# A change to a kernel

A Trainium2 kernel in Tile. Each change is traced through the code before it is run; then its result is given, and at the end why.

## The inputs

From the reference program:

~~~python
D_MODEL = 1024
BATCH = 1
SEQ = 512
DEPTH = 4
N_MIXERS = 3
N_MLA_LAYERS = (DEPTH + 2) // 3
N_SWA_LAYERS = (DEPTH + 1) // 3
N_FOX_LAYERS = DEPTH // 3
BLOCK = 128
NEG_INF = -1e30
RMS_EPS = 1e-6
LN_EPS = 1e-5
DEEPNORM_ALPHA = (2 * DEPTH) ** 0.25
DEEPNORM_BETA = (8 * DEPTH) ** -0.25
MLA_HEADS = 16
MLA_NOPE_DIM = 64
MLA_ROPE_DIM = 32
MLA_V_DIM = 64
MLA_Q_RANK = 384
MLA_KV_RANK = 256
ROPE_THETA = 10000.0
MLA_WIDTH = MLA_HEADS * MLA_V_DIM
MLA_IN = MLA_Q_RANK + MLA_KV_RANK + MLA_ROPE_DIM + MLA_WIDTH
SWA_Q_HEADS = 16
SWA_KV_HEADS = 4
SWA_GROUP = SWA_Q_HEADS // SWA_KV_HEADS
SWA_HEAD_DIM = 64
WINDOW = 128
SWA_WIDTH = SWA_Q_HEADS * SWA_HEAD_DIM
SWA_KV_WIDTH = SWA_KV_HEADS * SWA_HEAD_DIM
SWA_IN = 2 * SWA_WIDTH + 2 * SWA_KV_WIDTH
FOX_HEADS = 16
FOX_HEAD_DIM = 64
FOX_WIDTH = FOX_HEADS * FOX_HEAD_DIM
FOX_IN = 4 * FOX_WIDTH + FOX_HEADS
kernel_name = "hybrid_mla_swa_fox_deepnorm"
_drawn_inputs = setup_inputs
def setup_inputs(seed: int = 0) -> dict:
    key = jax.random.key(seed)
    ks = jax.random.split(key, 16)
    def nrm(k, shape, scale):
        return jax.random.normal(k, shape, jnp.float32) * scale
    return {
        "x": nrm(ks[0], (BATCH, SEQ, D_MODEL), 1.0),
        "ln_g": 1.0 + nrm(ks[1], (DEPTH, D_MODEL), 0.02),
        "ln_b": nrm(ks[2], (DEPTH, D_MODEL), 0.02),
        "mla_w_in": nrm(ks[3], (N_MLA_LAYERS, D_MODEL, MLA_IN), D_MODEL ** -0.5),
        "mla_q_norm": 1.0 + nrm(ks[4], (N_MLA_LAYERS, MLA_Q_RANK), 0.02),
        "mla_w_q_up": nrm(ks[5], (N_MLA_LAYERS, MLA_Q_RANK, MLA_HEADS * (MLA_NOPE_DIM + MLA_ROPE_DIM)), MLA_Q_RANK ** -0.5),
        "mla_kv_norm": 1.0 + nrm(ks[6], (N_MLA_LAYERS, MLA_KV_RANK), 0.02),
        "mla_w_kv_up": nrm(ks[7], (N_MLA_LAYERS, MLA_KV_RANK, MLA_HEADS * (MLA_NOPE_DIM + MLA_V_DIM)), MLA_KV_RANK ** -0.5),
        "mla_w_out": nrm(ks[8], (N_MLA_LAYERS, MLA_WIDTH, D_MODEL), DEEPNORM_BETA * MLA_WIDTH ** -0.5),
        "swa_w_in": nrm(ks[9], (N_SWA_LAYERS, D_MODEL, SWA_IN), D_MODEL ** -0.5),
        "swa_sinks": nrm(ks[10], (N_SWA_LAYERS, SWA_Q_HEADS), 0.5),
        "swa_w_out": nrm(ks[11], (N_SWA_LAYERS, SWA_WIDTH, D_MODEL), DEEPNORM_BETA * SWA_WIDTH ** -0.5),
        "fox_w_in": nrm(ks[12], (N_FOX_LAYERS, D_MODEL, FOX_IN), D_MODEL ** -0.5),
        "fox_b_f": jax.random.uniform(ks[13], (N_FOX_LAYERS, FOX_HEADS), jnp.float32, 1.0, 4.0),
        "fox_w_out": nrm(ks[14], (N_FOX_LAYERS, FOX_WIDTH, D_MODEL), DEEPNORM_BETA * FOX_WIDTH ** -0.5),
    }
def setup_inputs(seed=0):
    import zlib
    import numpy as np
    out = dict(_drawn_inputs(seed))
    spreads = {}
    factors = {'mla_q_norm': 8.0, 'mla_kv_norm': 8.0, 'swa_sinks': 8.0, 'fox_b_f': 2.877}
    for name, (base, spread) in spreads.items():
        noise = np.random.default_rng([zlib.crc32(name.encode()), seed]).standard_normal(out[name].shape)
        drawn = base * np.exp(spread * noise) if base else spread * noise
        out[name] = jnp.asarray(drawn.astype(out[name].dtype))
    for name, factor in factors.items():
        out[name] = (out[name] * factor).astype(out[name].dtype)
    return out
~~~

## The kernel

This version passes the check below. Parts that the changes do not touch are left out, as marked.

~~~python
import math
from contextlib import ExitStack
from itertools import chain, islice
import numpy as np
import concourse.bass as bass
import concourse.tile as tile
from concourse import mybir
from concourse._compat import with_exitstack
from concourse.masks import make_identity
F32 = mybir.dt.float32
F32R = mybir.dt.float32r
AF = mybir.ActivationFunctionType
ALU = mybir.AluOpType
PSUM = bass.MemoryType.PSUM
DRAM = bass.MemoryType.DRAM
D = 1024
S = 512
NT = S // 128
DEPTH = 4
H = 16
NP = H // 2
ALPHA = float((2 * DEPTH) ** 0.25)
LN_EPS = 1e-5
RMS_EPS = 1e-6
QR, KR = 384, 256
NEG = 1e30
DVE_LO = "O"
SUB = 1024
FOX_FIRST = (("K", 0), ("Q", 0), ("G", 0), ("K", 1), ("Q", 1), ("G", 1))
FOX_REST = (("Q", 2), ("K", 2), ("V", 1), ("Q", 3), ("K", 3), ("G", 2), ("Q", 4), ("K", 4), ("V", 2), ("G", 3), ("Q", 5), ("K", 5),
            ("G", 4), ("Q", 6), ("K", 6), ("G", 5), ("V", 3), ("Q", 7), ("K", 7), ("G", 6), ("G", 7))
def layer_units(kind):
    u = []
    if kind == 0:
        for t in range(3):
            u += [("T", t, 0, SUB), ("T", t, 1, SUB)]
        def V(qd):
            return [("V", qd, 0, 512)]
# ... lines 39 to 45 left out
    elif kind == 1:
        u += [("V", 0, 0, SUB), ("V", 0, 1, SUB), ("K", 0, 0, SUB), ("K", 1, 0, SUB), ("Q", 0, 0, SUB), ("G", 0, 0, SUB),
              ("Q", 1, 0, SUB)]
        for p in range(NP - 1):
            u.append(("G", p + 1, 0, SUB))
            if p + 2 < NP:
                u.append(("Q", p + 2, 0, SUB))
    else:
        u += [("V", 0, 0, SUB), ("V", 0, 1, SUB), ("F", 0, 0, SUB)]
        for n, a in FOX_FIRST + FOX_REST:
            u += [(n, a, 0, SUB), (n, a, 1, SUB)] if n == "V" else [(n, a, 0, SUB)]
    for t in range(2):
        u += [("O", t, s, SUB) for s in range(4)]
    return u
def all_units():
    out = []
    off = 0
    for layer in range(DEPTH):
        for (n, a, b, c) in layer_units(layer % 3):
            out.append(((layer, n, a, b), off, c))
            off += 128 * c
    return out, off
def pack_weights(inp):
    units, total = all_units()
    flat = np.zeros((total,), np.float32)
    def kblk(w, lo=0, hi=None):
        k = w.shape[0] // 128
        return w.reshape(k, 128, w.shape[1])[lo:hi].transpose(1, 0, 2).reshape(128, -1)
    for (layer, n, a, b), off, c in units:
        kind, j = layer % 3, layer // 3
        if kind == 0:
            w_in, w_out = inp["mla_w_in"][j], inp["mla_w_out"][j]
            if n == "T":
                ro = QR + KR
                kr = w_in[:, ro:ro + 32]
                ks = np.concatenate([kr[:, 16:], kr[:, :16]], 1)
                w = np.concatenate([w_in[:, :ro], kr, kr, ks, ks], 1)[:, a * 256:(a + 1) * 256]
                v = kblk(w, 4 * b, 4 * b + 4)
            elif n == "QK":
                wq = inp["mla_w_q_up"][j]
                wk = inp["mla_w_kv_up"][j].reshape(KR, H, 128)[:, 2 * a:2 * a + 2, :64].reshape(KR, 128)
                parts = []
                for h in (2 * a, 2 * a + 1):
                    wh = wq[:, h * 96:(h + 1) * 96]
                    nope, r1, r2 = wh[:, :64], wh[:, 64:80], wh[:, 80:96]
                    cols = [nope, r1, r2, r2, r1] if h % 2 == 0 else [r1, r2, r2, r1, nope]
                    parts.append(kblk(np.concatenate(cols, 1)))
                v = np.concatenate(parts + [kblk(wk)], 1)
            elif n == "V":
                wv = inp["mla_w_kv_up"][j].reshape(KR, H, 128)[:, 4 * a:4 * a + 4, 64:].reshape(KR, 256)
                v = kblk(wv)
            elif n == "G":
                g0 = QR + KR + 32
                v = kblk(w_in[:, g0 + a * 128:g0 + (a + 1) * 128])
        elif kind == 1:
# ... lines 101 to 103 left out
            elif n in ("K", "Q", "G"):
                g0 = {"Q": 0, "K": 1024, "G": 1536}[n]
                v = kblk(w_in[:, g0 + a * 128:g0 + (a + 1) * 128])
        else:
            w_in, w_out = inp["fox_w_in"][j], inp["fox_w_out"][j]
            if n == "V":
# ... lines 110 to 117 left out
def shape_consts():
    mask = np.zeros((128, S), np.float32)
    r = np.arange(128)
    mask[:, S - 128:] = np.where(r[None, :] <= r[:, None], 0.0, NEG)
    inv = (np.float32(10000.0) ** (-np.arange(0, 32, 2, dtype=np.float32) / np.float32(32))).astype(np.float32)
    ang = np.arange(S, dtype=np.float32)[:, None] * inv[None, :]
    cos, sin = np.cos(ang).astype(np.float32), np.sin(ang).astype(np.float32)
    c0 = -(96.0 ** -0.5)
# ... lines 126 to 131 left out
    slopes = 2.0 ** (-8.0 * np.arange(1, H + 1, dtype=np.float32) / H)
    dist = (r[:, None] + 128 - np.arange(256)[None, :]).astype(np.float32)
    ok = (dist >= 0) & (dist < 128)
    ali = np.where(ok[None], slopes[:, None, None].astype(np.float32) * dist[None], NEG).astype(np.float32)
    return {
        "mask": mask,
# ... lines 138 to 141 left out
class Net:
    def __init__(self, ctx, tc, t):
        self.tc, self.nc, self.t = tc, tc.nc, t
        nc = self.nc
        pool = lambda name, bufs, **k: ctx.enter_context(tc.tile_pool(name=name, bufs=bufs, **k))
# ... lines 147 to 154 left out
        self.p_p = pool("p", 2)
        self.p_g = pool("g", 4)
        self.p_o = pool("o", 2)
        self.p_hc = pool("hc", 1)
        self.p_cq = pool("cq", 1)
        self.p_s = pool("s", 6)
        self.p_st = pool("st", 2)
        self.ps_p = pool("ps_p", 3, space=PSUM)
# ... lines 163 to 165 left out
        self.dram = pool("dr", 1, space=DRAM)
        units, _ = all_units()
        self.units = units
        self.index = {u[0]: i for i, u in enumerate(units)}
        self.split_done = 0
        self.raw_done = 0
        self.raw, self.wh = {}, {}
        self.n = 0
        self.layer = 0
        self.tail_of = 0
        self.pending = []
        self.x_dram = self.dram.tile([NT, 128, D], F32, tag="xd", name="xd")
        self.c_dram = self.dram.tile([H, S], F32, tag="cd", name="cd")
        self.ident = self.const.tile([128, 128], F32, tag="ident", name="ident")
        make_identity(nc, self.ident)
        self.half = self.const.tile([128, 8], F32, tag="half", name="half")
        nc.vector.memset(self.half[:], -0.5)
    def nm(self, s):
        self.n += 1
        return f"{s}_{self.n}"
    def load_consts(self):
        nc, t = self.nc, self.t
        self.mask = self.const.tile([128, S], F32, tag="mask", name="mask")
        nc.sync.dma_start(self.mask[:], t["mask"])
        self.cs = self.const.tile([128, 2, S], F32, tag="cs", name="cs")
        nc.sync.dma_start(self.cs[:], t["cs"])
        self.gain = self.const.tile([128, 2, 5], F32, tag="gain", name="gain")
        nc.sync.dma_start(self.gain[:], t["gain"])
        self.sink = self.const.tile([128, H], F32, tag="sink", name="sink")
        nc.sync.dma_start(self.sink[:], t["sinks"][0:1, :].to_broadcast([128, H]))
        self.nsink = self.const.tile([128, H], F32, tag="nsink", name="nsink")
        nc.vector.tensor_scalar(self.nsink[:], self.sink[:], -1.0, None, op0=ALU.mult)
        self.bf = self.const.tile([H, 1], F32, tag="bf", name="bf")
        nc.sync.dma_start(self.bf[:], t["bf"])
    def _raw(self, i):
        while self.raw_done <= i and self.raw_done < len(self.units):
            k = self.raw_done
            _, off, c = self.units[k]
            r = self.p_wr.tile([128, SUB], F32, tag="wr", name=self.nm("wr"))
            self.nc.sync.dma_start(r[:, :c], self.t["w"][off:off + 128 * c].rearrange("(p n) -> p n", p=128))
            self.raw[k] = r
            self.raw_done += 1
    def _wtile(self, k):
        layer, name, a, b = self.units[k][0]
        if layer and name in "TV" and a == 0:
            pool, tag = ((self.p_qk, "qk"), (self.p_pt, "PT"))[b]
        elif name == "O" and a == 1 and b < 2:
            if b == 0:
                self.cq_w = self.p_cq.tile([128, 4, SUB], F32R, tag="cq", name=self.nm("wo"))
            return [self.cq_w[:, 2 * b + i, :] for i in range(2)]
        else:
            pool, tag = self.p_wh, "wh"
        return [pool.tile([128, SUB], F32R, tag=tag, name=self.nm("w")) for _ in range(2)]
    def _split(self, i):
        nc = self.nc
        while self.split_done <= i and self.split_done < len(self.units):
            k = self.split_done
            u = self.units[k][0]
            if u[0] > self.layer or (u[1] == "O" and u[2] == 1 and u[0] >= self.tail_of):
                return
            c = self.units[k][2]
            self._raw(k)
            w = self._wtile(k)
            r = self.raw.pop(k)
            nc.scalar.copy(w[0][:, :c], r[:, :c])
            eng = nc.vector if self.units[k][0][1] in DVE_LO else nc.gpsimd
            for a in range(0, c, 512):
                b = min(a + 512, c)
                eng.tensor_tensor(w[1][:, a:b], r[:, a:b], w[0][:, a:b].bitcast(F32), op=ALU.subtract)
            self.wh[k] = w
            self.split_done += 1
            self._raw(k + 2)
    def W(self, *key):
        i = self.index[key]
        self._split(i + 3)
        return self.wh[i]
    def mm(self, out, l, r, start, stop):
        self.nc.tensor.matmul(out, l, r, start=start, stop=stop)
    def lo(self, out, src, hi, eng=None):
        (eng or self.nc.vector).tensor_tensor(out, src, hi.bitcast(F32), op=ALU.subtract)
    def bank(self):
        return self.ps_p.tile([128, 512], F32, tag="pp", name=self.nm("pp"))
    def tproj_steps(self, w, off, nk, xh, xl, done, per=4):
        seq = [(0, 0, k) for k in range(nk)] + [(0, 1, k) for k in range(nk)] + [(1, 0, k) for k in range(nk)]
        w = w()
        ps = self.bank()
        for i, (wi, xi, k) in enumerate(seq):
            self.mm(ps[:], w[wi][:, off + k * 128:off + (k + 1) * 128], (xl if xi else xh)(k), i == 0, i == len(seq) - 1)
            if i % per == per - 1 and i + 1 < len(seq):
                yield
        done(ps)
        yield
    def xproj(self, key, done):
        return self.tproj_steps(lambda: self.W(*key), 0, 8, self.xh, self.xl, done)
    def run(self, *gens):
        for g in gens:
            for _ in g:
                pass
    def tokproj_steps(self, out, ws, n, lhs, tb, ks, start, stop, per=8):
        seq = [(k, a, b) for k in ks for (a, b) in ((0, 0), (1, 0), (0, 1))]
        for i, (k, a, b) in enumerate(seq):
            w, off = ws(k)
            self.mm(out, lhs(k, a, tb), w[b][:, off:off + n], start and i == 0, stop and i == len(seq) - 1)
            if i % per == per - 1:
                yield
    def x_transposes(self, xt, tb):
        nc = self.nc
        for g in range(2):
            ps = self.ps_t.tile([128, 512], F32, tag="pt", name=self.nm("pxt"))
# ... lines 275 to 279 left out
            hi = self.xT[:, 0, 4 * g:4 * g + 4, tb * 128:(tb + 1) * 128]
            lo = self.xT[:, 1, 4 * g:4 * g + 4, tb * 128:(tb + 1) * 128]
            nc.scalar.copy(hi, src)
            self.lo(lo, src, hi)
    def xh(self, k):
        return self.xT[:, 0, k, :]
    def xl(self, k):
        return self.xT[:, 1, k, :]
    def xblk(self, k, a, tb):
        return self.xT[:, a, k, tb * 128:(tb + 1) * 128]
    def gate_fin(self, ps):
        nc = self.nc
        g = self.p_g.tile([128, S], F32, tag="g", name=self.nm("g"))
        nc.scalar.activation(g[:], ps[:], AF.Tanh, scale=0.5)
        nc.vector.scalar_tensor_tensor(g[:], in0=g[:], scalar=1.0, in1=ps[:], op0=ALU.add, op1=ALU.mult)
        return g
    def gate(self, key, store, p):
        def done(ps):
            store[p] = self.gate_fin(ps)
        return self.xproj(key, done)
    def v_fin(self, v2, ps, tb):
        nc = self.nc
        src = ps.rearrange("p (h d) -> p h d", d=64)
        nc.scalar.activation(v2[:, tb, :, 0:64], src, AF.Copy, scale=0.5)
        nc.vector.scalar_tensor_tensor(v2[:, tb, :, 64:128], in0=src, scalar=0.5, in1=v2[:, tb, :, 0:64].bitcast(F32),
                                       op0=ALU.mult, op1=ALU.subtract)
    def vproj(self, keys, nk, lhs, store, qd, tbs=range(NT)):
        per = 4 if len(keys) == 2 else nk
        ps = None
        for tb in tbs:
            if tb == NT - 1:
                self.flush()
            ws = [self.W(*k) for k in keys]
            if qd not in store:
                store[qd] = self.p_vo.tile([128, NT, 4, 128], F32R, tag="vo", name=self.nm("v"))
            if tb % 2 == 0:
                ps = self.bank()
            out = ps[:, tb % 2 * 256:tb % 2 * 256 + 256]
            yield from self.tokproj_steps(out, lambda k: (ws[k // per], (k % per) * 256), 256, lhs, tb, range(nk), True, True,
                                            8 if nk == 8 else 6)
            self.v_fin(store[qd], out, tb)
        yield
    def softmax_tail(self, Ps, m, sums, h, sink=None):
        nc = self.nc
        if sink is not None:
            nc.vector.tensor_scalar(m[:], m[:], self.nsink[:, h:h + 1], None, op0=ALU.min)
        for v, c in Ps:
            nc.scalar.activation(v, v, AF.Exp, bias=m[:, c:c + 1], scale=-1.0, accum_out=sums[:, c:c + 1])
        if sink is not None:
            es = self.p_s.tile([128, NT], F32, tag="es", name=self.nm("es"))
            nc.scalar.activation(es[:], m[:], AF.Exp, bias=self.sink[:, h:h + 1], scale=1.0)
            nc.vector.tensor_tensor(sums[:], sums[:], es[:], op=ALU.add)
        rs = self.p_s.tile([128, NT], F32, tag="rs", name=self.nm("rs"))
# ... lines 333 to 338 left out
    def ptile(self, qb):
        return self.p_p.tile([128, 128 * (qb + 1)], F32, tag=f"P{qb}", name=self.nm("P"))
    def attn_s(self, h, st):
        env = {}
        def step(qb):
            if qb == 0:
                env["passes"] = st["passes"](h)
                env["bias"] = st["bias"](h)
                env["m"] = self.p_s.tile([128, NT], F32, tag="m", name=self.nm("m"))
                env["P"] = []
            n = 128 * (qb + 1)
            ps = self.ps_s.tile([128, 512], F32, tag="ss", name=self.nm("ss"))
            for i, (q, k) in enumerate(env["passes"]):
                self.mm(ps[:, :n], q[:, qb * 128:(qb + 1) * 128], k[:, :n], i == 0, i == len(env["passes"]) - 1)
            P = self.ptile(qb)
            env["bias"](qb, ps, P, env["m"])
            env["P"].append((P[:, :n], qb))
            if qb == NT - 1:
                sums = self.p_s.tile([128, NT], F32, tag="sm", name=self.nm("sm"))
# ... lines 358 to 360 left out
    CAUSAL_BANKS = ((0,), (1,), (2, 3))
    def pt_evac(self, ps, n):
        nc = self.nc
        pt = self.p_pt.tile([128, 2, 512], F32R, tag="PT", name=self.nm("PT"))
        nc.scalar.copy(pt[:, 0, :n], ps[:, :n])
        self.lo(pt[:, 1, :n], ps[:, :n], pt[:, 0, :n])
        return pt
    def attn_t(self, h, st):
        nc = self.nc
        def step(kbs):
            Ps = [v for v, _ in st["P"][h]]
            ps = self.ps_t.tile([128, 512], F32, tag="pt", name=self.nm("ptt"))
            c, locs = 0, []
            for kb in kbs:
                locs.append((kb, c))
                for qb in range(kb, NT):
                    nc.tensor.transpose(ps[:, c:c + 128], Ps[qb][:, kb * 128:(kb + 1) * 128], self.ident[:])
                    c += 128
            pt = self.pt_evac(ps, c)
            for kb, c0 in locs:
                st["PT"].setdefault(h, []).append((pt, c0, kb * 128, (NT - kb) * 128, kb))
        return [lambda k=k: step(k) for k in self.CAUSAL_BANKS]
    def attn_pv(self, h, st):
        nc = self.nc
        v2 = st["v2"](h)
        o_ps = self.ps_o.tile([128, 512], F32, tag="oo", name=self.nm("oo"))
        items = st["PT"].pop(h)
        nmm = 2 * len(items)
        i = 0
        for pt, c0, q0, n, kb in items:
            for a in range(2):
                self.mm(o_ps[:, q0:q0 + n], v2(kb), pt[:, a, c0:c0 + n], st["start"](kb) and a == 0, i == nmm - 1)
                i += 1
        p, odd = divmod(h, 2)
        if not odd:
            st["o"] = self.p_o.tile([128, S], F32, tag="o", name=self.nm("o"))
        o = st["o"]
        hc = self.p_hc.tile([128, S], F32, tag="hc", name=self.nm("hc"))
        a, b = (slice(64, 128), slice(0, 64)) if odd else (slice(0, 64), slice(64, 128))
        nc.scalar.copy(hc[a, :], o_ps[b, :])
        nc.vector.tensor_tensor(o[a, :], o_ps[a, :], hc[a, :], op=ALU.add)
        if odd:
            g = st["gate"].pop(p)
            if p % 2 == 0:
                st["oT"].append(self.p_vo.tile([128, 2, 2, S], F32R, tag="vo", name=self.nm("oT")))
            oT = st["oT"][-1]
            nc.gpsimd.tensor_tensor(o[:], o[:], g[:], op=ALU.mult)
            nc.scalar.copy(oT[:, p % 2, 0, :], o[:])
            self.lo(oT[:, p % 2, 1, :], o[:], oT[:, p % 2, 0, :], nc.gpsimd)
    def out_begin(self, layer, st):
        st["acc"] = {}
        st["stat"] = self.p_st.tile([128, NT, 2, 6], F32, tag="stat", name=self.nm("stat"))
        def steps():
            self.load_residual(layer, st)
            for tb in range(3):
                yield from self.out_mm(layer, st, 0, tb, list(range(6)), False)
            for tb in range(3):
                yield from self.out_mm(layer, st, 0, tb, [6], False)
            yield from self.out_mm(layer, st, 0, 3, list(range(7)), False)
            yield from self.out_mm(layer, st, 1, 0, list(range(6)), False)
        st["of"] = steps()
    def out_part(self, layer, st, n):
        if "of" not in st:
            self.out_begin(layer, st)
        yield from islice(st["of"], n)
    def out_mm(self, layer, st, half, tb, ks, stop):
        if (half, tb) not in st["acc"]:
            if (half, tb) in ((0, 3), (1, 0)):
                st["acc"][(half, tb)] = self.ps_s.tile([128, 512], F32, tag="ss", name=self.nm("po"))
            else:
                st["acc"][(half, tb)] = self.bank()
        out = st["acc"][(half, tb)][:]
        oT = st["oT"]
        return self.tokproj_steps(out, lambda k: (self.W(layer, "O", half, k // 2), (k % 2) * 512), 512,
                                  lambda k, a, b: oT[k // 2][:, k % 2, a, b * 128:(b + 1) * 128], tb, ks, ks[0] == 0, stop, 3)
    def out_res(self, layer, st, half, tb, out):
        nc = self.nc
        r = st["r"][tb][:, half * 512:(half + 1) * 512]
        nc.vector.scalar_tensor_tensor(r, in0=r, scalar=ALPHA, in1=out, op0=ALU.mult, op1=ALU.add)
        nc.vector.bn_stats(st["stat"][:, tb, half, :], r)
    def load_residual(self, layer, st):
        nc = self.nc
        st["r"] = []
        for tb in range(NT):
            r = self.p_kk.tile([128, D], F32, tag="kk", name=self.nm("r"))
            src = self.t["x"][tb * 128:(tb + 1) * 128, :] if layer == 0 else self.x_dram[tb]
            nc.sync.dma_start(r[:], src)
            st["r"].append(r)
    def load_gb(self, layer, st):
        nc = self.nc
        gb = []
        for n in ("ln_g", "ln_b"):
            for c in range(0, D, 512):
                r = self.ptile(3) if n == "ln_g" else self.p_o.tile([128, 512], F32, tag="o", name=self.nm(n))
                nc.sync.dma_start(r[:], self.t[n][layer:layer + 1, c:c + 512].to_broadcast([128, 512]))
                gb.append(r)
        st["gb"] = gb
    def layernorm(self, layer, st, tb):
        nc = self.nc
        r = st["r"][tb]
        mv = self.p_s.tile([128, 2], F32, tag="mv", name=self.nm("mv"))
        rstd = self.p_s.tile([128, 1], F32, tag="ve", name=self.nm("ve"))
        with self.tc.high_priority():
            nc.vector.bn_aggr(mv[:], st["stat"][:, tb].rearrange("p a b -> p (a b)"))
            nc.vector.tensor_scalar(rstd[:], mv[:, 1:2], LN_EPS, None, op0=ALU.add)
            nc.gpsimd.tensor_tensor(rstd[:], rstd[:], self.half[:, 0:1], op=ALU.pow)
        halves = [r[:, c * 512:(c + 1) * 512] for c in range(2)]
        for c, v in enumerate(halves):
            nc.vector.scalar_tensor_tensor(v, in0=v, scalar=mv[:, 0:1], in1=st["gb"][c][:], op0=ALU.subtract, op1=ALU.mult)
        for c, v in enumerate(halves):
            nc.vector.scalar_tensor_tensor(v, in0=v, scalar=rstd[:], in1=st["gb"][2 + c][:], op0=ALU.mult, op1=ALU.add)
        dst = self.t["out"][tb * 128:(tb + 1) * 128, :] if layer == DEPTH - 1 else self.x_dram[tb]
        nc.sync.dma_start(dst, r[:])
    def run_heads(self, layer, st, fills):
        st["P"], st["PT"], st["oT"] = {}, {}, []
        for f in st["s_fn"](0, st):
            f()
        for h in range(H - 2):
            sn, tn = st["s_fn"](h + 1, st), st["t_fn"](h, st)
            slots = [sn[:2], sn[2:3], sn[3:]] + [[t] for t in tn] + [[], [lambda: self.attn_pv(h, st)]]
            gens, total = fills[h]
            n, done = len(slots), 0
            gen = chain.from_iterable(gens)
            for i, sl in enumerate(slots):
                for f in sl:
                    f()
                want = (total * (i + 1) + n - 1) // n
                while done < want:
                    next(gen, None)
                    done += 1
            self.run(gen)
        with self.tc.manual_schedule(engines={mybir.EngineType.PE}):
            self.tail(layer, st)
    def tail(self, layer, st):
        h = H - 2
        self.tail_of = layer + 1
        sn, tn, tl = st["s_fn"](h + 1, st), st["t_fn"](h, st), st["t_fn"](h + 1, st)
        f = lambda n: [lambda: self.run(self.out_part(layer, st, n))]
        seq = sn[:2] + tn[:1] + sn[2:3] + tn[1:2] + sn[3:] + tn[2:] + f(4) + [lambda: self.attn_pv(h, st)] + f(6)
        seq += tl[:1] + f(1) + tl[1:] + f(3) + [lambda: self.attn_pv(h + 1, st)] + f(99)
        for s in seq:
            s()
        self.finish(layer, st)
    def finish(self, layer, st):
# ... lines 505 to 507 left out
        self.layer = layer + 1
        for tb in range(NT):
            self.run(self.out_mm(layer, st, 0, tb, [7], True))
            self.out_res(layer, st, 0, tb, st["acc"][(0, tb)][:])
        if not last:
            self.new_xT()
        for tb in range(NT):
            self.run(self.out_mm(layer, st, 1, tb, list(range(8)) if tb else [6, 7], True))
            self.out_res(layer, st, 1, tb, st["acc"][(1, tb)][:])
            self.layernorm(layer, st, tb)
            if tb and not last:
                self.x_transposes(st["r"][tb - 1], tb - 1)
        if not last:
            self.pending.append(lambda: self.x_transposes(st["r"][NT - 1], NT - 1))
    def flush(self):
        while self.pending:
            self.pending.pop(0)()
    def new_xT(self):
        self.xT = self.p_xT.tile([128, 2, 8, S], F32R, tag="xT", name=self.nm("xT"))
    def mla(self, layer):
        nc = self.nc
        j = layer // 3
        st = {"gate": {}, "outs": None}
        krt = self.p_g.tile([128, NT, 2, 64], F32, tag="g", name=self.nm("krt"))
        nc.sync.dma_start(krt[:], self.t["krt"])
        cqk = [self.p_kk.tile([128, 1024], F32, tag="kk", name=self.nm("cqk")) for _ in range(NT)]
        ssq = self.p_s.tile([128, 4, NT], F32, tag="ssq", name=self.nm("ssq"))
        pieces = {0: [(0, 256, 0)], 1: [(0, 128, 1), (128, 128, 2)], 2: [(0, 128, 3)]}
        for t in range(3):
            ws = [self.W(layer, "T", t, 0), self.W(layer, "T", t, 1)]
            for tp in range(2):
                ps = self.bank()
                for i in range(2):
                    tb = 2 * tp + i
                    if tb == NT - 1:
                        self.flush()
                    out = ps[:, i * 256:(i + 1) * 256]
                    self.run(self.tokproj_steps(out, lambda k: (ws[k // 4], (k % 4) * 256), 256, self.xblk, tb, range(8), True, True))
                    nc.vector.tensor_copy(cqk[tb][:, t * 256:(t + 1) * 256], out)
                    for o, n, c in pieces[t]:
                        jk = self.p_hc.tile([128, S], F32, tag="hc", name=self.nm("jk"))
                        nc.scalar.activation(jk[:, :n], out[:, o:o + n], AF.Square, accum_out=ssq[:, c, tb:tb + 1])
        rr = self.p_s.tile([128, NT, 2], F32, tag="rr", name=self.nm("rr"))
        for tb in range(NT):
            for a, n in ((0, QR), (1, KR)):
                v = rr[:, tb, a:a + 1]
                nc.vector.tensor_tensor(v, ssq[:, 2 * a, tb:tb + 1], ssq[:, 2 * a + 1, tb:tb + 1], op=ALU.add)
                nc.vector.tensor_scalar(v, v, 1.0 / n, RMS_EPS, op0=ALU.mult, op1=ALU.add)
            with self.tc.high_priority():
                nc.gpsimd.tensor_tensor(rr[:, tb, :], rr[:, tb, :], self.half[:, :2], op=ALU.pow)
            x = cqk[tb]
            nc.vector.tensor_scalar(x[:, :QR], x[:, :QR], rr[:, tb, 0:1], None, op0=ALU.mult)
            nc.vector.tensor_scalar(x[:, QR:QR + KR], x[:, QR:QR + KR], rr[:, tb, 1:2], None, op0=ALU.mult)
            a, b = x[:, 640:704], x[:, 704:768]
            nc.vector.tensor_tensor(a, a, krt[:, tb, 0, :], op=ALU.mult)
            nc.vector.tensor_tensor(b, b, krt[:, tb, 1, :], op=ALU.mult)
            nc.vector.tensor_tensor(a, a, b, op=ALU.add)
        for p in range(2):
            self.run(self.gate((layer, "G", p, 0), st["gate"], p))
        cT = self.p_cq.tile([128, 2, 5, S], F32R, tag="cq", name=self.nm("cT"))
        for c in range(5):
            ps = self.ps_t.tile([128, 512], F32, tag="pt", name=self.nm("pc"))
            for tb in range(NT):
                nc.tensor.transpose(ps[:, tb * 128:(tb + 1) * 128], cqk[tb][:, c * 128:(c + 1) * 128], self.ident[:])
            g = self.gain[:, j, c:c + 1]
            nc.scalar.activation(cT[:, 0, c, :], ps[:], AF.Copy, scale=g)
            nc.vector.scalar_tensor_tensor(cT[:, 1, c, :], in0=ps[:], scalar=g, in1=cT[:, 0, c, :].bitcast(F32),
                                           op0=ALU.mult, op1=ALU.subtract)
        ps = self.ps_t.tile([128, 512], F32, tag="pt", name=self.nm("pkr"))
        for tb in range(NT):
            nc.tensor.transpose(ps[:64, tb * 128:(tb + 1) * 128], cqk[tb][:, 640:704], self.ident[:])
        kt = [[self.p_kk.tile([128, 2, S], F32R, tag="kk", name=self.nm("kt")) for _ in range(2)] for _ in range(2)]
        for odd in range(2):
            rows = slice(0, 64) if odd else slice(64, 128)
            for b in range(2):
                nc.scalar.copy(kt[odd][b][rows, 0, :], ps[:64, :])
                nc.vector.tensor_copy(kt[odd][b][rows, 1, :], ps[:64, :])
        krh = self.p_g.tile([128, S], F32, tag="g", name=self.nm("krh"))
        nc.vector.tensor_tensor(krh[:64, :], ps[:64, :], kt[1][0][0:64, 0, :].bitcast(F32), op=ALU.subtract)
        for odd in range(2):
            rows = slice(0, 64) if odd else slice(64, 128)
            for b in range(2):
                nc.vector.tensor_copy(kt[odd][b][rows, 1, :], krh[:64, :])
        cqh, cql = (lambda k: cT[:, 0, k, :]), (lambda k: cT[:, 1, k, :])
        ckh, ckl = (lambda k: cT[:, 0, 3 + k, :]), (lambda k: cT[:, 1, 3 + k, :])
        qt = {}
        def kproj(p):
            def done(ps):
                for odd in range(2):
                    rows = slice(64, 128) if odd else slice(0, 64)
                    t = kt[odd][p % 2]
                    nc.scalar.copy(t[rows, 0, :], ps[rows, :])
                    self.lo(t[rows, 1, :], ps[rows, :], t[rows, 0, :])
            return self.tproj_steps(lambda: self.W(layer, "QK", p, 0), 768, 2, ckh, ckl, done, 3)
        def qproj(h):
            p, odd = divmod(h, 2)
            def done(ps):
                nc.vector.tensor_tensor(ps[:], ps[:], self.cs[:, odd, :], op=ALU.mult)
                t = self.p_qk.tile([128, 2, S], F32R, tag="qk", name=self.nm("q"))
                nc.scalar.copy(t[:, 0, :], ps[:])
                self.lo(t[:, 1, :], ps[:], t[:, 0, :])
                qt[h] = t
            return self.tproj_steps(lambda: self.W(layer, "QK", p, 0), 384 * odd, 3, cqh, cql, done, 3)
        def passes(h):
            p, odd = divmod(h, 2)
            q, k = qt.pop(h), kt[odd][p % 2]
            return [(q[:, 0, :], k[:, 0, :]), (q[:, 0, :], k[:, 1, :]), (q[:, 1, :], k[:, 0, :])]
        def bias(h):
            def f(qb, ps, P, m):
                n = 128 * (qb + 1)
                nc.vector.tensor_tensor_reduce(out=P[:, :n], in0=ps[:, :n], in1=self.mask[:, S - n:], scale=1.0, scalar=3e38,
                                               op0=ALU.add, op1=ALU.min, accum_out=m[:, qb:qb + 1])
            return f
        vs = {}
        vlhs = lambda k, a, tb: cT[:, a, 3 + k, tb * 128:(tb + 1) * 128]
        vp = lambda qd, tbs=range(NT): self.vproj([(layer, "V", qd, 0)], 2, vlhs, vs, qd, tbs)
        gp = lambda p: self.gate((layer, "G", p, 0), st["gate"], p)
        st.update(passes=passes, bias=bias, start=lambda kb: kb == 0, s_fn=self.attn_s, t_fn=self.attn_t,
                  v2=lambda h: (lambda kb: vs[h // 4][:, kb, h % 4, :]))
        self.run(kproj(0), qproj(0), qproj(1), vp(0))
        fills = []
        op = lambda n: self.out_part(layer, st, n)
        for p in range(NP - 1):
            g = gp(p + 2) if p + 2 < NP else iter(())
            fills.append(([kproj(p + 1), qproj(2 * p + 2), islice(g, 3)], 8))
            fills.append(([qproj(2 * p + 3)] + ([vp((p + 1) // 2)] if p % 2 else []) + [g], 11 if p % 2 else 6))
        fills[12] = (fills[12][0] + [op(4)], 9)
        fills[13] = (fills[13][0] + [op(6)], 9)
        self.run_heads(layer, st, fills)
    def swa(self, layer):
        nc = self.nc
        st = {"gate": {}, "outs": None}
        ali = self.p_cq.tile([128, H, 256], F32, tag="cq", name=self.nm("ali"))
        nc.sync.dma_start(ali[:], self.t["alibi"])
        vs = {}
        self.run(self.vproj([(layer, "V", 0, 0), (layer, "V", 0, 1)], 8, self.xblk, vs, 0))
        kt = {}
        self.run(self.kproj((layer, "K", 0, 0), kt, 0), self.kproj((layer, "K", 1, 0), kt, 1))
        qt = {}
        qp = lambda p: self.qproj((layer, "Q", p, 0), qt, p)
        gp = lambda p: self.gate((layer, "G", p, 0), st["gate"], p)
        def s_fn(h, st):
            env = {}
            kv = h // 4
            def step(qb):
                if qb == 0:
                    env["m"] = self.p_s.tile([128, NT], F32, tag="m", name=self.nm("m"))
                    env["passes"] = self.stacked_passes(qt, *kt[kv // 2], h, kv % 2)
                    if h % 2 == 1:
                        qt.pop(h // 2)
                    env["P"] = []
                if qb % 2 == 0:
                    env["ps"] = self.ps_s.tile([128, 2, 256], F32, tag="ss", name=self.nm("ss"))
                ps, m, pss = env["ps"], env["m"], env["passes"]
                P = self.ptile(qb)
                k0, n = (0, 128) if qb == 0 else ((qb - 1) * 128, 256)
                for a, (q, k) in enumerate(pss):
                    self.mm(ps[:, qb % 2, 256 - n:], q[:, qb * 128:(qb + 1) * 128], k[:, k0:k0 + n], a == 0, a == len(pss) - 1)
                nc.vector.tensor_tensor_reduce(out=P[:, :n], in0=ps[:, qb % 2, 256 - n:], in1=ali[:, h, 256 - n:],
                                               scale=1.0, scalar=3e38, op0=ALU.add, op1=ALU.min,
                                               accum_out=m[:, qb:qb + 1])
                env["P"].append((P[:, :n], qb))
                if qb == NT - 1:
                    sums = self.p_s.tile([128, NT], F32, tag="sm", name=self.nm("sm"))
                    self.softmax_tail(env["P"], m, sums, h, sink=True)
                    st["P"][h] = env["P"]
            return [lambda qb=qb: step(qb) for qb in range(NT)]
        def t_fn(h, st):
            def step(kbs):
                Ps = [v for v, _ in st["P"][h]]
                blk = lambda qb, own: Ps[qb][:, -128:] if own else Ps[qb][:, :128]
                ps = self.ps_t.tile([128, 512], F32, tag="pt", name=self.nm("ptt"))
                c, locs = 0, []
# ... lines 681 to 687 left out
                for kb, c0 in locs:
                    st["PT"].setdefault(h, []).append((pt, c0, kb * 128, min(256, (NT - kb) * 128), kb))
                if len(st["PT"][h]) == NT:
                    a = st["PT"][h]
                    st["PT"][h] = [a[0], a[2], a[1], a[3]]
            return [lambda k=k: step(k) for k in ((0, 1), (2, 3))]
        st.update(start=lambda kb: kb == 0, s_fn=s_fn, t_fn=t_fn, v2=lambda h: (lambda kb: vs[0][:, kb, h // 4, :]))
        self.run(qp(0), gp(0), qp(1))
        fills = []
        for p in range(NP - 1):
            fills.append(([gp(p + 1)], 6))
            fills.append(([qp(p + 2)] if p + 2 < NP else [self.out_part(layer, st, 6)], 6))
        self.run_heads(layer, st, fills)
    def k_fin(self, ps):
        nc = self.nc
        kl = self.p_kk.tile([128, 2, S], F32R, tag="kk", name=self.nm("kl"))
        kd = self.p_kk.tile([128, 2, S], F32R, tag="kk", name=self.nm("kd"))
        nc.scalar.copy(kl[:, 0, :], ps[:])
        self.lo(kl[:, 1, :], ps[:], kl[:, 0, :])
        for odd in range(2):
            rows = slice(64 * odd, 64 * odd + 64)
            for half in range(2):
                nc.sync.dma_start(kd[64 * half:64 * half + 64, odd, :].bitcast(F32), kl[rows, 0, :].bitcast(F32))
        return kd, kl
    def kproj(self, key, store, p):
        def done(ps):
            store[p] = self.k_fin(ps)
        return self.xproj(key, done)
    def qproj(self, key, store, p):
        nc = self.nc
        def done(ps):
            t = self.p_qk.tile([128, 2, S], F32R, tag="qk", name=self.nm("q"))
            for odd in range(2):
                own = slice(64 * odd, 64 * odd + 64)
                oth = slice(64 - 64 * odd, 128 - 64 * odd)
                nc.scalar.activation(t[own, odd, :], ps[own, :], AF.Copy, scale=-0.125)
                nc.vector.scalar_tensor_tensor(t[oth, odd, :], in0=ps[own, :], scalar=-0.125, in1=t[own, odd, :].bitcast(F32),
                                               op0=ALU.mult, op1=ALU.subtract)
            store[p] = t
        return self.xproj(key, done)
    def stacked_passes(self, qt, kd, kl, h, kside):
        odd = h % 2
        q = qt[h // 2][:, odd, :]
        rows = slice(64 * odd, 64 * odd + 64)
        if odd == kside:
            return [(q, kd[:, kside, :]), (q[rows], kl[rows, 1, :])]
        return [(q, kd[:, kside, :]), (q[rows], kl[rows, 1, :])]
    def fox(self, layer):
        nc = self.nc
        st = {"gate": {}, "outs": None}
        vs, qt, kt = {}, {}, {}
        vp = lambda qd, tbs=range(NT): self.vproj([(layer, "V", qd, 0), (layer, "V", qd, 1)], 8, self.xblk, vs, qd, tbs)
        env = {}
        self.run(vp(0), self.xproj((layer, "F", 0, 0), lambda ps: env.update(ps=ps)))
        ps = env["ps"]
        z = self.p_g.tile([H, S], F32, tag="g", name=self.nm("z"))
        e = self.p_g.tile([H, S], F32, tag="g", name=self.nm("e"))
# ... lines 745 to 750 left out
        cum = self.p_g.tile([H, S], F32, tag="g", name=self.nm("cum"))
# ... lines 752 to 754 left out
        cb = self.p_cq.tile([128, 2, 2, S], F32, tag="cq", name=self.nm("cb"))
        def load_c(h):
            b = h % 2
            nc.sync.dma_start(cb[:, b, 0, :], self.c_dram[h:h + 1, :].to_broadcast([128, S]))
            v = lambda i: cb[:, b, i, :].rearrange("p (a n) -> p a n", n=128)
            nc.gpsimd.tensor_tensor(v(1), v(0), self.mask[:, S - 128:].unsqueeze(1).to_broadcast([128, NT, 128]), op=ALU.add)
        def bias(h):
            load_c(h)
            b = h % 2
            def f(qb, ps, P, m):
                n = 128 * qb
                if qb:
                    nc.vector.tensor_tensor_reduce(out=P[:, :n], in0=ps[:, :n], in1=cb[:, b, 0, :n], scale=1.0, scalar=3e38,
                                                   op0=ALU.add, op1=ALU.min, accum_out=m[:, qb:qb + 1])
                nc.vector.tensor_tensor_reduce(out=P[:, n:n + 128], in0=ps[:, n:n + 128], in1=cb[:, b, 1, n:n + 128], scale=1.0,
                                               scalar=(m[:, qb:qb + 1] if qb else 3e38), op0=ALU.add, op1=ALU.min,
                                               accum_out=m[:, qb:qb + 1])
            return f
        def passes(h):
            p, odd = divmod(h, 2)
            r = self.stacked_passes(qt, kt[p][0], kt[p][1], h, odd)
            if odd:
                qt.pop(p), kt.pop(p)
            return r
# ... lines 779 to 781 left out
        st.update(passes=passes, bias=bias, start=lambda kb: kb == 0, s_fn=self.attn_s, t_fn=self.attn_t,
                  v2=lambda h: (lambda kb: vs[h // 4][:, kb, h % 4, :]))
# ... lines 784 to 786 left out
        fills = [([islice(rest, 12)], 12) for _ in range(H - 4)]
# ... lines 788 to 790 left out
def trunk(ctx, tc, t):
# ... lines 792 to 794 left out
    for tb in range(NT):
        r = net.p_kk.tile([128, D], F32, tag="kk", name=net.nm("x0"))
# ... lines 797 to 801 left out
    for tb in range(NT):
        net.x_transposes(x0[tb], tb)
    for layer in range(DEPTH):
        (net.mla, net.swa, net.fox)[layer % 3](layer)
def kernel(**inputs):
# ... lines 807 to 809 left out
    nm = inp["mla_q_norm"].shape[0]
# ... lines 811 to 824 left out
    for k, v in arrays.items():
        t[k] = nc.dram_tensor(f"in_{k}", v.shape, mybir.dt.from_np(v.dtype), kind="ExternalInput").ap()
        feed[f"in_{k}"] = v
    t["out"] = nc.dram_tensor("out", (S, D), F32, kind="ExternalOutput").ap()
# ... lines 829 to 833 left out
~~~

## The check

Each version is built for the chip and then run in the instruction-level simulator with its race detector on. The run must end, and the outputs must be finite and agree with the reference within bounds. A version can fail by a data race, a semaphore race, a deadlock, NaN or inf, wrong values, a read of memory that it has not written, or a refusal by the build. The simulator fills memory that was never written with NaN and refuses most reads of bytes that still belong to an earlier tile. Tile gives a tile its slot at its first write; tiles of one tag take their slots in the order in which the code first writes them, while other ready work may be reordered; a deadlock over slots is found when the kernel is built.

## Change 1, to the kernel above

~~~diff
--- before.py
+++ after.py
@@ -24,8 +24,9 @@
 RMS_EPS = 1e-6
 QR, KR = 384, 256
 NEG = 1e30
-DVE_LO = "O"
+DVE_LO = "OT"
 SUB = 1024
+T_ORDER = (((0, 0), (0, 1)), ((1, 0), (1, 1)), ((0, 2), (1, 2)), ((2, 0), (2, 1)), ((0, 3), (1, 3)), ((2, 2), (2, 3)))
 FOX_FIRST = (("K", 0), ("Q", 0), ("G", 0), ("K", 1), ("Q", 1), ("G", 1))
 FOX_REST = (("Q", 2), ("K", 2), ("V", 1), ("Q", 3), ("K", 3), ("G", 2), ("Q", 4), ("K", 4), ("V", 2), ("G", 3), ("Q", 5), ("K", 5),
             ("G", 4), ("Q", 6), ("K", 6), ("G", 5), ("V", 3), ("Q", 7), ("K", 7), ("G", 6), ("G", 7))
@@ -173,6 +174,7 @@
         self.n = 0
         self.layer = 0
         self.tail_of = 0
+        self.hold = len(units)
         self.pending = []
         self.x_dram = self.dram.tile([NT, 128, D], F32, tag="xd", name="xd")
         self.c_dram = self.dram.tile([H, S], F32, tag="cd", name="cd")
@@ -207,7 +209,7 @@
             self.raw_done += 1
     def _wtile(self, k):
         layer, name, a, b = self.units[k][0]
-        if layer and name in "TV" and a == 0:
+        if (name == "T" or (name == "V" and layer % 3)) and a == 0:
             pool, tag = ((self.p_qk, "qk"), (self.p_pt, "PT"))[b]
         elif name == "O" and a == 1 and b < 2:
             if b == 0:
@@ -237,7 +239,7 @@
             self._raw(k + 2)
     def W(self, *key):
         i = self.index[key]
-        self._split(i + 3)
+        self._split(max(i, min(i + 3, self.hold)))
         return self.wh[i]
     def mm(self, out, l, r, start, stop):
         self.nc.tensor.matmul(out, l, r, start=start, stop=stop)
@@ -471,10 +473,12 @@
             nc.vector.scalar_tensor_tensor(v, in0=v, scalar=rstd[:], in1=st["gb"][2 + c][:], op0=ALU.mult, op1=ALU.add)
         dst = self.t["out"][tb * 128:(tb + 1) * 128, :] if layer == DEPTH - 1 else self.x_dram[tb]
         nc.sync.dma_start(dst, r[:])
-    def run_heads(self, layer, st, fills):
+    def run_heads(self, layer, st, fills, pre=iter(()), npre=3):
         st["P"], st["PT"], st["oT"] = {}, {}, []
         for f in st["s_fn"](0, st):
             f()
+            self.run(islice(pre, npre))
+        self.run(pre)
         for h in range(H - 2):
             sn, tn = st["s_fn"](h + 1, st), st["t_fn"](h, st)
             slots = [sn[:2], sn[2:3], sn[3:]] + [[t] for t in tn] + [[], [lambda: self.attn_pv(h, st)]]
@@ -533,39 +537,44 @@
         cqk = [self.p_kk.tile([128, 1024], F32, tag="kk", name=self.nm("cqk")) for _ in range(NT)]
         ssq = self.p_s.tile([128, 4, NT], F32, tag="ssq", name=self.nm("ssq"))
         pieces = {0: [(0, 256, 0)], 1: [(0, 128, 1), (128, 128, 2)], 2: [(0, 128, 3)]}
-        for t in range(3):
+        rr = self.p_s.tile([128, NT, 2], F32, tag="rr", name=self.nm("rr"))
+        def t_block(t, tb, out):
             ws = [self.W(layer, "T", t, 0), self.W(layer, "T", t, 1)]
-            for tp in range(2):
-                ps = self.bank()
-                for i in range(2):
-                    tb = 2 * tp + i
-                    if tb == NT - 1:
-                        self.flush()
-                    out = ps[:, i * 256:(i + 1) * 256]
-                    self.run(self.tokproj_steps(out, lambda k: (ws[k // 4], (k % 4) * 256), 256, self.xblk, tb, range(8), True, True))
-                    nc.vector.tensor_copy(cqk[tb][:, t * 256:(t + 1) * 256], out)
-                    for o, n, c in pieces[t]:
-                        jk = self.p_hc.tile([128, S], F32, tag="hc", name=self.nm("jk"))
-                        nc.scalar.activation(jk[:, :n], out[:, o:o + n], AF.Square, accum_out=ssq[:, c, tb:tb + 1])
-        rr = self.p_s.tile([128, NT, 2], F32, tag="rr", name=self.nm("rr"))
-        for tb in range(NT):
+            self.run(self.tokproj_steps(out, lambda k: (ws[k // 4], (k % 4) * 256), 256, self.xblk, tb, range(8), True, True))
+            nc.vector.tensor_copy(cqk[tb][:, t * 256:(t + 1) * 256], out)
+            for o, n, c in pieces[t]:
+                jk = self.ptile(1 + tb % 2)
+                nc.scalar.activation(jk[:, :n], out[:, o:o + n], AF.Square, accum_out=ssq[:, c, tb:tb + 1])
+        def t_norm(tb):
+            x = cqk[tb]
             for a, n in ((0, QR), (1, KR)):
                 v = rr[:, tb, a:a + 1]
                 nc.vector.tensor_tensor(v, ssq[:, 2 * a, tb:tb + 1], ssq[:, 2 * a + 1, tb:tb + 1], op=ALU.add)
                 nc.vector.tensor_scalar(v, v, 1.0 / n, RMS_EPS, op0=ALU.mult, op1=ALU.add)
             with self.tc.high_priority():
                 nc.gpsimd.tensor_tensor(rr[:, tb, :], rr[:, tb, :], self.half[:, :2], op=ALU.pow)
-            x = cqk[tb]
+            nc.vector.tensor_scalar(x[:, QR:QR + KR], x[:, QR:QR + KR], rr[:, tb, 1:2], None, op0=ALU.mult)
             nc.vector.tensor_scalar(x[:, :QR], x[:, :QR], rr[:, tb, 0:1], None, op0=ALU.mult)
-            nc.vector.tensor_scalar(x[:, QR:QR + KR], x[:, QR:QR + KR], rr[:, tb, 1:2], None, op0=ALU.mult)
             a, b = x[:, 640:704], x[:, 704:768]
             nc.vector.tensor_tensor(a, a, krt[:, tb, 0, :], op=ALU.mult)
             nc.vector.tensor_tensor(b, b, krt[:, tb, 1, :], op=ALU.mult)
             nc.vector.tensor_tensor(a, a, b, op=ALU.add)
+        self.hold = self.index[(layer, "T", 2, 1)]
+        for pair in T_ORDER:
+            ps = self.bank()
+            if pair[0] == (2, 2):
+                self.hold = len(self.units)
+            if pair[0] == (0, NT - 1):
+                self.flush()
+            for i, (t, tb) in enumerate(pair):
+                t_block(t, tb, ps[:, i * 256:(i + 1) * 256])
+            for t, tb in pair:
+                if t == 2:
+                    t_norm(tb)
         for p in range(2):
             self.run(self.gate((layer, "G", p, 0), st["gate"], p))
         cT = self.p_cq.tile([128, 2, 5, S], F32R, tag="cq", name=self.nm("cT"))
-        for c in range(5):
+        for c in (3, 4, 0, 1, 2):
             ps = self.ps_t.tile([128, 512], F32, tag="pt", name=self.nm("pc"))
             for tb in range(NT):
                 nc.tensor.transpose(ps[:, tb * 128:(tb + 1) * 128], cqk[tb][:, c * 128:(c + 1) * 128], self.ident[:])
@@ -579,15 +588,10 @@
         kt = [[self.p_kk.tile([128, 2, S], F32R, tag="kk", name=self.nm("kt")) for _ in range(2)] for _ in range(2)]
         for odd in range(2):
             rows = slice(0, 64) if odd else slice(64, 128)
-            for b in range(2):
-                nc.scalar.copy(kt[odd][b][rows, 0, :], ps[:64, :])
-                nc.vector.tensor_copy(kt[odd][b][rows, 1, :], ps[:64, :])
-        krh = self.p_g.tile([128, S], F32, tag="g", name=self.nm("krh"))
-        nc.vector.tensor_tensor(krh[:64, :], ps[:64, :], kt[1][0][0:64, 0, :].bitcast(F32), op=ALU.subtract)
-        for odd in range(2):
-            rows = slice(0, 64) if odd else slice(64, 128)
-            for b in range(2):
-                nc.vector.tensor_copy(kt[odd][b][rows, 1, :], krh[:64, :])
+            t = kt[odd][0]
+            nc.scalar.copy(t[rows, 0, :], ps[:64, :])
+            self.lo(t[rows, 1, :], ps[:64, :], t[rows, 0, :])
+            nc.sync.dma_start(kt[odd][1][rows].bitcast(F32), t[rows].bitcast(F32))
         cqh, cql = (lambda k: cT[:, 0, k, :]), (lambda k: cT[:, 1, k, :])
         ckh, ckl = (lambda k: cT[:, 0, 3 + k, :]), (lambda k: cT[:, 1, 3 + k, :])
         qt = {}
@@ -624,7 +628,7 @@
         gp = lambda p: self.gate((layer, "G", p, 0), st["gate"], p)
         st.update(passes=passes, bias=bias, start=lambda kb: kb == 0, s_fn=self.attn_s, t_fn=self.attn_t,
                   v2=lambda h: (lambda kb: vs[h // 4][:, kb, h % 4, :]))
-        self.run(kproj(0), qproj(0), qproj(1), vp(0))
+        self.run(kproj(0), qproj(0))
         fills = []
         op = lambda n: self.out_part(layer, st, n)
         for p in range(NP - 1):
@@ -633,7 +637,7 @@
             fills.append(([qproj(2 * p + 3)] + ([vp((p + 1) // 2)] if p % 2 else []) + [g], 11 if p % 2 else 6))
         fills[12] = (fills[12][0] + [op(4)], 9)
         fills[13] = (fills[13][0] + [op(6)], 9)
-        self.run_heads(layer, st, fills)
+        self.run_heads(layer, st, fills, chain(qproj(1), vp(0)), 5)
     def swa(self, layer):
         nc = self.nc
         st = {"gate": {}, "outs": None}
~~~

### Trace

1. Hunks in order.
 - `DVE_LO = "OT"` moves the low-part subtract of T units from GpSimd to VectorE. `T_ORDER` is a new list of six pairs.
 - `self.hold` is a new cap on look-ahead splitting.
 - `_wtile`: T with a == 0 now uses tags "qk" and "PT" in layer 0 as well; V keeps this for kinds 1 and 2.
 - `W`: the split target becomes `max(i, min(i + 3, self.hold))`.
 - `run_heads`: gains `pre` and `npre`, drained between the four score steps of head 0.
 - `mla`: the T projection is reordered, `jk` moves from tag "hc" to P1/P2, and norms run per block; cT is filled in order 3, 4, 0, 1, 2.
 - `kt`: the rope rows of `kt[odd][0]` are computed once and copied by DMA to `kt[odd][1]`; `krh` is gone.
 - The `qproj(1), vp(0)` run moves into `pre`.

2. Subtract on VectorE. `self.units[k][0][1] in DVE_LO` is a substring test: "T" and "O" match, while "QK", "V", "G", "K", "Q" and "F" do not. The operands `r`, `w[0]` and `w[1]` all start at partition 0, so the quadrant rule for two SBUF inputs is met.

3. T0 in "qk" and "PT". Each tile is `[128, SUB]` F32R, 4096 bytes per partition. `[128, 2, S]` in "qk" and `[128, 2, 512]` in "PT" are also 4096, so neither tag grows. Layer 3 already placed T0 there. Could T0 now be held while another tile of the tag must be written first? The last reads of T0 are at pair ((0,3),(1,3)). The next qk write is in `qproj(0)`, and the next PT write is in `pt_evac`, both later in the code. No cycle follows.

4. Weights alive together. T1 and T2 use tag "wh", two tiles per unit. With layer 0 indices T units are 0..5 and `hold` = 5.
 - Trip 1: W(T,0,0) splits to 3, W(T,0,1) to 4.
 - Trip 2, pair (1,0),(1,1): `min(5, 5)` then `min(6, 5)`, so to 5.
 - Trip 3, pair (0,2),(1,2): nothing new.
 - Trip 4, pair (2,0),(2,1): `min(7, 5)` = 5.
 - Trip 5, pair (0,3),(1,3): T0 and T1 are read for the last time.
 - Trip 6: `hold` becomes `len(self.units)`, so W(T,2,0) goes to 7 and W(T,2,1) to 8.

 The most wh tiles that must live together are units 2..5, which is 8. The p_wh count is left out. Does the printed code already need 8? In `out_begin`, tb 0..2 read O0 units 0..2, then `[6]` reads unit 3, then tb = 3 runs `list(range(7))` and reads units 0..3 again. Unit 0 is therefore live when unit 3 is first written, so four units, 8 tiles, must coexist in the passing code. The cap keeps a ninth tile from being queued before T1's last read, and units 6 to 8 wait only on T1 matmuls already issued in the code. The deadlock suspicion closes at `self.hold = self.index[(layer, "T", 2, 1)]`.

5. Layer 3. `finish` of layer 2 has `hold` = len, reaching three units past its O1 unit 3: T0 b=0, T0 b=1 and T1 b=0, as earlier. Then `mla` caps at T2 b=1. The O1 tiles are read in `finish`, before any of these trips, so their release does not depend on layer 3.

6. Flush. In layer 3 the tb = 3 columns of xT are written by the pending `x_transposes`. Is any tb = 3 block read first? Pairs 1 to 4 use tb 0, 1, 0, 1, 2, 2, 0, 1. Pair 5 starts with (0, 3), where `pair[0] == (0, NT - 1)` flushes. tb = 2 was transposed in `finish` at its tb = 3 trip. The first writes of cqk go 0, 1, 2, 3, with cqk[3] after the flush has issued the readers of `r[3]`. Ordering holds.

7. PSUM in the pairs. One bank per pair, halves of 256 fp32, each a complete group with start True and stop True. The second start clears the bank's bits after the first group has finished, and the PSUM page says that only bits are cleared, not data, so the first half stays readable. Copy and Square read the first half before TensorE writes the second: here, within one tile, same-bank accesses from different engines are serialised by the dependency tracker.

8. Statistics before `t_norm`. For tb = 0: ssq columns 0 from (0,0), 1 and 2 from (1,0), 3 from (2,0); the norm follows pair 4. tb = 1 is alike. For tb = 2: (0,2), (1,2), then (2,2) in pair 6. For tb = 3: (0,3), (1,3), (2,3). cqk columns 0:768 are complete at each norm; `krt` is loaded at the top. `rr` is created before the closures use it, and only its own tb row is read. Swapping the two scalings touches disjoint ranges, 384:640 and 0:384.

9. `jk = self.ptile(1 + tb % 2)`. Widths are 256 for P1 and 384 for P2; the largest n is 256 (pieces[0]). It fits. The content is never read and each tile is released after its own write. Earlier P1 and P2 tiles of layer 2 are read by transposes in its tail, all before `finish`.

10. cT order. The loop writes all five columns of both halves before `kproj(0)` reads columns 3 and 4 and `qproj(0)` reads 0..2. `self.gain[:, j, c:c + 1]` is indexed by c, so a permutation changes nothing.

11. Rope rows. For odd = 0, `rows` is 64:128. `nc.scalar.copy(t[rows, 0, :], ps[:64, :])` is followed by `self.lo(t[rows, 1, :], ps[:64, :], t[rows, 0, :])`. The inputs are PSUM at partition 0 and SBUF at partition 64. Is this pairing legal? The earlier code subtracted `kt[1][0][0:64]`, equal partitions, so this operand is new. The Trainium skill's VectorE page limits the refusal and the hang clause to two SBUF inputs whose start partitions differ; here only one input is in SBUF. Its PSUM page allows one tensor input from PSUM. Both inputs have 64 lanes, and the output in quadrant 2 matches a shift already used by `qproj` in swa (`t[oth]` from `ps[own]`). No stated rule refuses it. The value is ps minus its rounded copy, as the old `krh` was.

12. DMA copy. `kt[odd][1][rows].bitcast(F32)` from `t[rows].bitcast(F32)` moves [64, 2, 512] within SBUF, both slices in place, with the bitcast form of `k_fin`. Both halves of `t[rows]` are written earlier. `kproj(0)` writes the other 64 rows of `kt[odd][0]`, and `kproj(1)` the other rows of `kt[odd][1]`. Every row of each kt tile has a writer before `passes` reads it. The first-write order is kt[0][0], kt[0][1], kt[1][0], kt[1][1], after all cqk transposes, so kk slots free without a cycle. Nothing else names `krh`.

13. `pre`. Before head 0's scores, `kproj(0), qproj(0)` have run, so `qt.pop(0)` and kt[0][0] exist. `qproj(1)` has 9 passes at per = 3: yields after 2 and 5, then one after `done`, 3 in all. `vp(0)` yields once per tb (6 matmuls, per 6) and once at the end, 5 in all. Four slices of 5 allow 20, so all 8 are consumed, and `self.run(pre)` drains any remainder. Then head 1's scores find `qt[1]`, and `attn_pv(0)` finds `vs[0]`. The W order stays QK0, QK0, QK0, V0. The shared default `iter(())` is empty for swa and fox, where `islice` yields nothing. vproj banks come from ps_p and score banks from ps_s.

14. Weighing. The sites tested for stale reads, slot cycles and bank sharing each close on a printed line; left-out pool counts bear only on the 8 wh tiles, which `out_begin` already demands. The riskiest new access is the `lo` with PSUM at partition 0 against SBUF at 64; it is closed by the rule covering only pairs of SBUF inputs. The forecast is that the version passes.

Verdict before the run: it passes the check (chance of passing: 84 in 100).

### Result

The version passed the check.

## Why change 1 passed

A near version deadlocked:

~~~text
DeadlockException: Deadlock detected!
Tile w_36_241 (needed by I-243, InstTensorCopy from kernel.py::232) is waiting for a slot of tag 'wh' of pool 'wh' (bufs=8); all of that tag's slots are held by w_24_213, w_25_214, w_27_220, w_28_221, w_30_227, w_31_228, w_33_234, w_34_235.
Tile wr_44_308 (needed by I-309, InstDMACopy from kernel.py::207) is waiting for a slot of tag 'wr' of pool 'wr' (bufs=3); all of that tag's slots are held by wr_32_232, wr_35_239, wr_38_246.
If the tiles on a line above must be live at the same time, raise bufs= for their tag or give some of them another tag.
  line 836, in kernel: with tile.TileContext(nc, schedule_with_timeline_sim=True) as tc:
~~~

From that version to this one (the hunks that bear on the fault; 6 others are left out):

~~~diff
--- before.py
+++ after.py
@@ -210,5 +210,5 @@
     def _wtile(self, k):
         layer, name, a, b = self.units[k][0]
-        if layer and name in "TV" and a == 0:
+        if (name == "T" or (name == "V" and layer % 3)) and a == 0:
             pool, tag = ((self.p_qk, "qk"), (self.p_pt, "PT"))[b]
         elif name == "O" and a == 1 and b < 2:
~~~

The place nearest to breaking is the "wh" pool, while six T units overlap under `T_ORDER`. Pair ((2,0),(2,1)) reads T2 before pair ((0,3),(1,3)) makes the last reads of T0 and T1.

The line that keeps it right is `if (name == "T" or (name == "V" and layer % 3)) and a == 0:`. In layer 0 it sends T0's four tiles to "qk" and "PT". T1 and T2 then need 4 units × 2 tiles = 8, and the message gives `bufs=8`. `min(i + 3, self.hold)` keeps the next unit out until the last pair.

The near version tested `if layer and name in "TV"`, false in layer 0, so T0 also used "wh": 12 tiles in all. The eight holders in the message are likely T0 and T1, and `w_36_241` likely T2's first tile. T0 frees only after pair five, whose "pp" bank must first be written after pair four's, and pair four needs T2. That closes the cycle. The "wr" line likely follows from it: raw tiles wait for splits that cannot run.

The rule comes from the code's first-write order and the message's slot count. The build found this deadlock, so no program reached a chip.

The trace in hindsight. Steps 3 and 4 decided it: T0 leaves "wh", and T1 plus T2 make 8 tiles. The inference from `out_begin` that 8 must fit is confirmed by `bufs=8`.

Step 4 is false in "units 6 to 8 wait only on T1 matmuls". T1 frees four tiles, enough for units 6 and 7. Unit 8 is split by `W(layer, "T", 2, 1)` before the (2,2) and (2,3) matmuls and needs T2's slots. Those matmuls need nothing from unit 8, so no cycle follows.

Step 14 is false in "left-out pool counts bear only on the 8 wh tiles": T0 also takes two "qk" and two "PT" slots. Those counts, and "kk" in step 12, are left out; the pass settles that they suffice. Step 11's legality is settled for the build and simulator; a chip run is not run.

To carry over. When a change interleaves loops over weight tiles that were consumed one after another, count per layer and per tag the tiles live between first write and last read, and compare with the tag's slots, checking conditions that send one layer's tiles to another pool.
